# Tile scheduling mode for the whole kernel: timeline-simulated scheduling replaced by linearized program order

A Trainium2 kernel in Tile, reviewed for correctness before it was run.

## The reference

~~~python
import math
import jax, jax.numpy as jnp
from jax import lax
import numpy as np
D_MODEL = 1024
BATCH = 1
SEQ = 1024
DEPTH = 2
GRID_W = 64
CTX_LEN = 256
N_MIXERS = 2
HEAD_DIM = 64
N_HEADS = D_MODEL // HEAD_DIM
A_KV_HEADS = 4
A_GROUPS = N_HEADS // A_KV_HEADS
A_WINDOW = 128
A_BLOCK = 128
A_INNER = N_HEADS * HEAD_DIM
A_KV_DIM = A_KV_HEADS * HEAD_DIM
A_IN_DIM = 2 * A_INNER + 2 * A_KV_DIM
B_KH_MAX = 8
B_KW = 16
B_QW = 16
B_REG_W = 2 * B_KW
B_INNER = N_HEADS * HEAD_DIM
B_IN_DIM = 4 * B_INNER
ROPE_BASE = 10000.0
LN_EPS = 1e-5
NEG_INF = -1e30
DEEPNORM_ALPHA = (2.0 * DEPTH) ** 0.25
DEEPNORM_BETA = (8.0 * DEPTH) ** -0.25
N_LAYERS_A = (DEPTH + 1) // 2
N_LAYERS_B = DEPTH // 2
kernel_name = "hybrid_window_gqa_neighbourhood_diffusion_trunk"
def layer_norm(x, g, b):
    xf = x.astype(jnp.float32)
    mu = jnp.mean(xf, axis=-1, keepdims=True)
    var = jnp.mean(jnp.square(xf - mu), axis=-1, keepdims=True)
    y = (xf - mu) * lax.rsqrt(var + LN_EPS)
    return (y * g.astype(jnp.float32) + b.astype(jnp.float32)).astype(x.dtype)
def axial_rope_tables(n_tok):
    t = jnp.arange(n_tok)
    row = (t // GRID_W).astype(jnp.float32)
    col = (t % GRID_W).astype(jnp.float32)
    n_freq = HEAD_DIM // 4
    inv = ROPE_BASE ** (-jnp.arange(n_freq, dtype=jnp.float32) / n_freq)
    ang_r = row[:, None] * inv[None]
    ang_c = col[:, None] * inv[None]
    return (jnp.cos(ang_r), jnp.sin(ang_r), jnp.cos(ang_c), jnp.sin(ang_c))
def _rotate(x, cos, sin):
    a, b = jnp.split(x, 2, axis=-1)
    cos = cos[None, :, None, :].astype(x.dtype)
    sin = sin[None, :, None, :].astype(x.dtype)
    return jnp.concatenate([a * cos - b * sin, b * cos + a * sin], axis=-1)
def apply_axial_rope(x, rope):
    cos_r, sin_r, cos_c, sin_c = rope
    xr, xc = jnp.split(x, 2, axis=-1)
    return jnp.concatenate([_rotate(xr, cos_r, sin_r), _rotate(xc, cos_c, sin_c)], axis=-1)
def ctx_attention(q, k, v, sink):
    B, C = q.shape[0], q.shape[1]
    s = jnp.einsum('bqkgd,bckd->bkgqc', q, k).astype(jnp.float32) * (HEAD_DIM ** -0.5)
    if sink is not None:
        s_sink = jnp.broadcast_to(sink[None, :, :, None, None], s.shape[:-1] + (1,))
        p = jax.nn.softmax(jnp.concatenate([s, s_sink], axis=-1), axis=-1)[..., :C]
    else:
        p = jax.nn.softmax(s, axis=-1)
    o = jnp.einsum('bkgqc,bckd->bqkgd', p.astype(v.dtype), v)
    return o.reshape(B, C, -1)
def _split_a(p):
    return jnp.split(p, [A_INNER, A_INNER + A_KV_DIM, A_INNER + 2 * A_KV_DIM], axis=-1)
def mixer_a(u, uc, w_in, w_out, sink, rope, ctx_out):
    B, S, _ = u.shape
    C = uc.shape[1]
    scale = HEAD_DIM ** -0.5
    q, k, v, g = _split_a(u @ w_in)
    q = apply_axial_rope(q.reshape(B, S, N_HEADS, HEAD_DIM), rope).reshape(B, S, A_KV_HEADS, A_GROUPS, HEAD_DIM)
    k = apply_axial_rope(k.reshape(B, S, A_KV_HEADS, HEAD_DIM), rope)
    v = v.reshape(B, S, A_KV_HEADS, HEAD_DIM)
    qc, kc, vc, gc = _split_a(uc @ w_in)
    kc = kc.reshape(B, C, A_KV_HEADS, HEAD_DIM)
    vc = vc.reshape(B, C, A_KV_HEADS, HEAD_DIM)
    sink_l = sink.reshape(A_KV_HEADS, A_GROUPS).astype(jnp.float32)
    span = A_BLOCK + 2 * A_WINDOW
    pad = ((0, 0), (A_WINDOW, A_WINDOW), (0, 0), (0, 0))
    kp = jnp.pad(k, pad)
    vp = jnp.pad(v, pad)
    def block(bi):
        start = bi * A_BLOCK
        qb = lax.dynamic_slice_in_dim(q, start, A_BLOCK, axis=1)
        kb = lax.dynamic_slice_in_dim(kp, start, span, axis=1)
        vb = lax.dynamic_slice_in_dim(vp, start, span, axis=1)
        qi = start + jnp.arange(A_BLOCK)
        kj = start - A_WINDOW + jnp.arange(span)
        mask = (jnp.abs(qi[:, None] - kj[None, :]) <= A_WINDOW) & (kj >= 0)[None, :] & (kj < S)[None, :]
        s_lat = jnp.einsum('bqkgd,bjkd->bkgqj', qb, kb).astype(jnp.float32) * scale
        s_lat = jnp.where(mask, s_lat, NEG_INF)
        s_ctx = jnp.einsum('bqkgd,bckd->bkgqc', qb, kc).astype(jnp.float32) * scale
        s_sink = jnp.broadcast_to(sink_l[None, :, :, None, None], s_lat.shape[:-1] + (1,))
        p = jax.nn.softmax(jnp.concatenate([s_lat, s_ctx, s_sink], axis=-1), axis=-1)
        p_lat = p[..., :span].astype(v.dtype)
        p_ctx = p[..., span:span + C].astype(v.dtype)
        o = jnp.einsum('bkgqj,bjkd->bqkgd', p_lat, vb) + jnp.einsum('bkgqc,bckd->bqkgd', p_ctx, vc)
        return o.reshape(B, A_BLOCK, A_INNER)
    o = lax.map(block, jnp.arange(S // A_BLOCK))
    o = jnp.transpose(o, (1, 0, 2, 3)).reshape(B, S, A_INNER)
    y = (o * jax.nn.silu(g)) @ w_out
    if not ctx_out:
        return y, None
    oc = ctx_attention(qc.reshape(B, C, A_KV_HEADS, A_GROUPS, HEAD_DIM), kc, vc, sink_l)
    yc = (oc * jax.nn.silu(gc)) @ w_out
    return y, yc
def mixer_b(u, uc, w_in, w_out, rel_bias, ctx_out):
    B, S, _ = u.shape
    C = uc.shape[1]
    rows = S // GRID_W
    kh = min(B_KH_MAX, rows)
    scale = HEAD_DIM ** -0.5
    q, k, v, g = jnp.split(u @ w_in, 4, axis=-1)
    q = q.reshape(B, rows, GRID_W, N_HEADS, HEAD_DIM)
    k = k.reshape(B, rows, GRID_W, N_HEADS, HEAD_DIM)
    v = v.reshape(B, rows, GRID_W, N_HEADS, HEAD_DIM)
    qc, kc, vc, gc = jnp.split(uc @ w_in, 4, axis=-1)
    kc = kc.reshape(B, C, N_HEADS, HEAD_DIM)
    vc = vc.reshape(B, C, N_HEADS, HEAD_DIM)
    n_cb = GRID_W // B_QW
    c0 = np.arange(n_cb) * B_QW
    cs_blk = np.clip(c0 - B_KW // 2, 0, GRID_W - B_REG_W)
    key_col = cs_blk[:, None] + np.arange(B_REG_W)
    q_col = c0[:, None] + np.arange(B_QW)
    cs_q = np.clip(q_col - B_KW // 2, 0, GRID_W - B_KW)
    col_mask = (key_col[:, None, :] >= cs_q[:, :, None]) & (key_col[:, None, :] < cs_q[:, :, None] + B_KW)
    col_idx = np.clip(key_col[:, None, :] - q_col[:, :, None] + (B_KW - 1), 0, 2 * B_KW - 2)
    key_col = jnp.asarray(key_col, dtype=jnp.int32)
    col_idx = jnp.asarray(col_idx, dtype=jnp.int32)
    col_mask = jnp.asarray(col_mask)[:, :, None, :]
    bias_tab = rel_bias.astype(jnp.float32)
    def row_block(r):
        rs = jnp.clip(r - kh // 2, 0, rows - kh)
        q_r = lax.dynamic_index_in_dim(q, r, axis=1, keepdims=False).reshape(B, n_cb, B_QW, N_HEADS, HEAD_DIM)
        k_rows = lax.dynamic_slice_in_dim(k, rs, kh, axis=1)
        v_rows = lax.dynamic_slice_in_dim(v, rs, kh, axis=1)
        k_reg = k_rows[:, :, key_col]
        v_reg = v_rows[:, :, key_col]
        s = jnp.einsum('bnqhd,brnjhd->bhnqrj', q_r, k_reg).astype(jnp.float32) * scale
        row_idx = rs + jnp.arange(kh) - r + (B_KH_MAX - 1)
        bias = bias_tab[:, row_idx[:, None, None, None], col_idx[None]]
        s = s + jnp.transpose(bias, (0, 2, 3, 1, 4))[None]
        s = jnp.where(col_mask, s, NEG_INF).reshape(B, N_HEADS, n_cb, B_QW, kh * B_REG_W)
        s_ctx = jnp.einsum('bnqhd,bchd->bhnqc', q_r, kc).astype(jnp.float32) * scale
        p = jax.nn.softmax(jnp.concatenate([s, s_ctx], axis=-1), axis=-1)
        p_lat = p[..., :kh * B_REG_W].reshape(B, N_HEADS, n_cb, B_QW, kh, B_REG_W).astype(v.dtype)
        p_ctx = p[..., kh * B_REG_W:].astype(v.dtype)
        o = jnp.einsum('bhnqrj,brnjhd->bnqhd', p_lat, v_reg) + jnp.einsum('bhnqc,bchd->bnqhd', p_ctx, vc)
        return o.reshape(B, GRID_W, B_INNER)
    o = lax.map(row_block, jnp.arange(rows))
    o = jnp.transpose(o, (1, 0, 2, 3)).reshape(B, S, B_INNER)
    y = (o * jax.nn.silu(g)) @ w_out
    if not ctx_out:
        return y, None
    oc = ctx_attention(qc.reshape(B, C, N_HEADS, 1, HEAD_DIM), kc[:, :, :, :], vc, None)
    yc = (oc * jax.nn.silu(gc)) @ w_out
    return y, yc
def setup_inputs(seed: int = 0) -> dict:
    key = jax.random.key(seed)
    ks = jax.random.split(key, 14)
    f32 = jnp.float32
    d = D_MODEL
    return {
        "x": jax.random.normal(ks[0], (BATCH, SEQ, d), f32),
        "c": jax.random.normal(ks[1], (BATCH, d), f32),
        "ctx": jax.random.normal(ks[2], (BATCH, CTX_LEN, d), f32),
        "c_ctx": jax.random.normal(ks[3], (d,), f32),
        "w_ada": jax.random.normal(ks[4], (DEPTH, d, 3 * d), f32) * d ** -0.5,
        "b_ada": 0.01 * jax.random.normal(ks[5], (DEPTH, 3 * d), f32),
        "ln_g": 1.0 + 0.05 * jax.random.normal(ks[6], (DEPTH, d), f32),
        "ln_b": 0.02 * jax.random.normal(ks[7], (DEPTH, d), f32),
        "a_w_in": jax.random.normal(ks[8], (N_LAYERS_A, d, A_IN_DIM), f32) * d ** -0.5,
        "a_w_out": jax.random.normal(ks[9], (N_LAYERS_A, A_INNER, d), f32) * (A_INNER ** -0.5 * DEEPNORM_BETA),
        "a_sink": 0.5 * jax.random.normal(ks[10], (N_LAYERS_A, N_HEADS), f32),
        "b_w_in": jax.random.normal(ks[11], (N_LAYERS_B, d, B_IN_DIM), f32) * d ** -0.5,
        "b_w_out": jax.random.normal(ks[12], (N_LAYERS_B, B_INNER, d), f32) * (B_INNER ** -0.5 * DEEPNORM_BETA),
        "b_rel_bias": 0.5 * jax.random.normal(ks[13], (N_LAYERS_B, N_HEADS, 2 * B_KH_MAX - 1, 2 * B_KW - 1), f32),
    }
def reference(x, c, ctx, c_ctx, w_ada, b_ada, ln_g, ln_b, a_w_in, a_w_out, a_sink, b_w_in, b_w_out, b_rel_bias):
    S = x.shape[1]
    rope = axial_rope_tables(S)
    silu_c = jax.nn.silu(c)
    silu_cc = jax.nn.silu(c_ctx)
    h, hc = x, ctx
    for i in range(DEPTH):
        shift, scale, gate = jnp.split(silu_c @ w_ada[i] + b_ada[i], 3, axis=-1)
        shift_c, scale_c, gate_c = jnp.split(silu_cc @ w_ada[i] + b_ada[i], 3, axis=-1)
        ctx_out = i < DEPTH - 1
        u = h * (1.0 + scale[:, None, :]) + shift[:, None, :]
        uc = hc * (1.0 + scale_c) + shift_c
        j = i // N_MIXERS
        if i % N_MIXERS == 0:
            y, yc = mixer_a(u, uc, a_w_in[j], a_w_out[j], a_sink[j], rope, ctx_out)
        else:
            y, yc = mixer_b(u, uc, b_w_in[j], b_w_out[j], b_rel_bias[j], ctx_out)
        h = layer_norm(DEEPNORM_ALPHA * h + gate[:, None, :] * y, ln_g[i], ln_b[i])
        if ctx_out:
            hc = layer_norm(DEEPNORM_ALPHA * hc + gate_c * yc, ln_g[i], ln_b[i])
    return h
_drawn_inputs = setup_inputs
def setup_inputs(seed=0):
    import zlib
    import numpy as np
    out = dict(_drawn_inputs(seed))
    spreads = {}
    factors = {'b_ada': 8.0, 'a_sink': 34.269, 'b_rel_bias': 4.999, 'ctx': 2.826}
    for name, (base, spread) in spreads.items():
        noise = np.random.default_rng([zlib.crc32(name.encode()), seed]).standard_normal(out[name].shape)
        drawn = base * np.exp(spread * noise) if base else spread * noise
        out[name] = __import__('jax').numpy.asarray(drawn.astype(out[name].dtype))
    for name, factor in factors.items():
        out[name] = (out[name] * factor).astype(out[name].dtype)
    return out
~~~

## The kernel before

This version passed the check below.

Parts that the change does not touch are left out, as marked.

~~~python
import math
from contextlib import ExitStack, nullcontext
import ml_dtypes
import numpy as np
import concourse.bass as bass
import concourse.tile as tile
from concourse import bacc, mybir
from concourse.bass_utils import run_bass_kernel_spmd
F32 = mybir.dt.float32
F32R = mybir.dt.float32r
BF16 = mybir.dt.bfloat16
AF = mybir.ActivationFunctionType
ALU = mybir.AluOpType
PSUM = bass.MemoryType.PSUM
DRAM = bass.MemoryType.DRAM
P = 128
D = 1024
S = 1024
C = 256
T = S + C
NH = 16
KT = D // P
ALPHA = math.sqrt(2.0)
EPS = 1e-5
NEG = -1e30
SWAP = [(j + 16) % 32 for j in range(32)]
CHUNKS = ((0, 512), (512, 512), (1024, 256))
AHEAD_A, LIFT_A = 3, 80
AHEAD_B, LIFT_B = 3, 40
BARE_B = 108
SDOTS = (1, 3)
SEG = (7, 7, 7, 7, 7, 7, 6, 0)
# ... lines 33 to 37 left out
class Tokens:
    def __init__(self, pool, name):
        self.t = [
            [pool.tile([P, KT, n], F32R, tag=f"{x}{c}", bufs=1, name=f"{name}{x}{c}") for c, (_, n) in enumerate(CHUNKS)]
# ... lines 42 to 46 left out
class OutWeights:
    def __init__(self, pool, name):
        self.pool, self.name, self.t = pool, name, {}
    def half(self, nh):
        self.t[nh] = [self.pool.tile([P, KT, 512], F32R, tag=f"{x}{nh}", bufs=1, name=f"{self.name}{x}{nh}") for x in "hl"]
# ... lines 52 to 54 left out
def build(tc, i, out):
# ... lines 56 to 59 left out
    def pool(name, side="left", **kw):
        st = ExitStack()
        p = st.enter_context(tc.tile_pool(name=name, bufs=1, side=side, reuse_waits="tile", **kw))
        return p, st
    dr = es.enter_context(tc.tile_pool(name="dr", bufs=1, space=DRAM))
    ps = es.enter_context(tc.tile_pool(name="ps", bufs=1, space=PSUM))
    def psbig(name):
        return ps.tile([P, 1024], F32, tag="big", bufs=2, name=name)
    def psone(name):
        return ps.tile([P, 512], F32, tag="one", bufs=4, name=name)
    cp = es.enter_context(tc.tile_pool(name="cp", bufs=1, side="left"))
    ident = cp.tile([P, P], F32, name="ident")
    cT = cp.tile([P, KT, 2], F32, name="cT")
    dma(cT, i["cT"])
    dma(ident, i["ident"])
    bad = cp.tile([P, 48], F32, name="bad")
    dma(bad, i["bada"])
    lnc = cp.tile([P, 2, KT], F32, name="lnc")
    dma(lnc, i["lnc"])
    half = cp.tile([P, 1], F32, name="half")
    nc.vector.memset(half, -0.5)
    dcol = cp.tile([P, 32, 2], F32, name="dcol")
    colA = cp.tile([P, 2, KT], F32, name="colA")
    colB = cp.tile([P, 2, KT], F32, name="colB")
    kdA = dr.tile([2, 256, T], F32, name="kdA")
    vdA = dr.tile([T, 4, P], F32, name="vdA")
    ogd = [dr.tile([8, P, T], F32, name=f"ogd{l}") for l in range(2)]
    zdd = dr.tile([S, D], F32, name="zdd")
    qdB = [dr.tile([2, P, S], F32, name=f"qdB{p}") for p in range(8)]
    kdB = [dr.tile([2, P, T], F32, name=f"kdB{p}") for p in range(8)]
    vdB = [dr.tile([T, 4, P], F32, name=f"vdB{q}") for q in range(4)]
# ... lines 91 to 93 left out
    def raw_tile(name):
        return wp.tile([P, 512], F32, tag="wraw", bufs=2, name=name)
    class Weights:
# ... lines 97 to 107 left out
        def split(self, upto):
            while self.ns < min(upto, self.cap):
# ... lines 110 to 112 left out
                if 4 <= j < 8:
                    t = pp.tile([P, 2, 512], F32R, tag="wada", bufs=6, name=f"wv{j}")
                    hi, lo = t[:, 0], t[:, 1]
                else:
                    hi = wp.tile([P, 512], F32R, tag="whi", bufs=4, name=f"wh{j}")
                    lo = wp.tile([P, 512], F32R, tag="wlo", bufs=4, name=f"wl{j}")
# ... lines 119 to 132 left out
    NA = len(srcs)
# ... lines 134 to 195 left out
    def st_tile(pl):
        return pl.tile([P, 2, 512], F32R, tag="st", bufs=2, name="st")
# ... lines 198 to 208 left out
    def g_evac(pl, g):
        def evac(pt, t0, n):
            th = pl.tile([P, 512], F32, tag="ra", bufs=1, name="th")
# ... lines 212 to 233 left out
    def sm_first(pl, sc, width, bias, scale, init, name):
        s = Sub()
        s.w = width
        s.t = pl.tile([P, 641], F32, tag="s", bufs=3, name=f"s_{name}")
        s.m = pl.tile([P, 1], F32, tag="m", bufs=4, name=f"m_{name}")
        s.sum = pl.tile([P, 1], F32, tag="sum", bufs=4, name=f"sum_{name}")
        s.rs = pl.tile([P, 1], F32, tag="rs", bufs=4, name=f"rs_{name}")
# ... lines 241 to 256 left out
    def sm_transpose(s, order, pt, hl, name):
# ... lines 258 to 262 left out
        a = name[0] == "A"
        with lift(20 if a else 0):
            nc.scalar.copy(pt.hi[:, :n, hl, :], tv)
        with lift(60 if a else 0):
            nc.vector.tensor_tensor(pt.lo[:, :n, hl, :], tv, f32(pt.hi[:, :n, hl, :]), ALU.subtract)
    def pt_tile(pl, name):
        return Split(
            pl.tile([P, 5, 2, P], F32R, tag="pth", bufs=2, name=f"pth_{name}"),
            pl.tile([P, 5, 2, P], F32R, tag="ptl", bufs=2, name=f"ptl_{name}"),
        )
    def wo_piece(wo, src, j):
# ... lines 274 to 276 left out
        r = f32(wp.tile([P, 512], F32R, tag="whi" if j % 2 else "wlo", bufs=4, name=f"wor{j}"))
# ... lines 278 to 295 left out
    def og_split(pl, rs, tag):
        t = pl.tile([P, 2, KT, P], F32R, tag=tag, bufs=1, name="og")
# ... lines 298 to 304 left out
    def og_small(rs):
        o = []
        for r in rs:
            n = r.shape[1]
            h, l = (
                wp.tile([P, 512], F32R, tag=x, bufs=4, name="og")[:, : n * P].rearrange("p (k t) -> p k t", k=n)
# ... lines 311 to 316 left out
    HALVES = (slice(0, 512), slice(512, 1024))
# ... lines 318 to 330 left out
    def ln_stats(pl, st):
        mv = pl.tile([P, 2], F32, tag="mv", bufs=2, name="mv")
        rs = pl.tile([P, 2], F32, tag="rsd", bufs=2, name="rsd")
# ... lines 334 to 342 left out
    th0 = pp.tile([P, KT, 2], F32, name="th0")
    sil = pp.tile([P, KT, 2], F32, name="sil")
    zero = pp.tile([P, 512], BF16, name="zero")
    nc.vector.memset(zero, 0.0)
    wm = psone("warm")
    for _ in range(12):
        mm(wm, zero[:, 0:P], zero, start=True, stop=True)
    nc.scalar.activation(th0, cT, AF.Tanh, scale=0.5)
    nc.vector.scalar_tensor_tensor(sil, th0, 1.0, cT, ALU.add, ALU.mult)
    nc.vector.tensor_scalar(sil, sil, 0.5, None, ALU.mult)
    nc.vector.tensor_scalar(bad[:, 8:16], bad[:, 8:16], 1.0, None, ALU.add)
    cos = ap_.tile([P, S], F32, name="cos")
    sin = ap_.tile([P, S], F32, name="sin")
    msk = ap_.tile([P, 1152], BF16, name="msk")
    nsk = ap_.tile([P, NH], F32, name="nsk")
    adc = pp.tile([P, KT, 2, 2], F32, name="adc")
    def rope_evac(store, pl, bufs):
        def evac(pt, t0, n):
# ... lines 361 to 363 left out
            a = pl.tile([P, 512], F32, tag="ra", bufs=bufs, name="ra")
            b = pl.tile([P, 512], F32, tag="rb", bufs=bufs, name="rb")
# ... lines 366 to 378 left out
    scb = [dt.tile([P, D], F32, name=f"scb{v}") for v in range(2)]
# ... lines 380 to 387 left out
    def dot(t, v, acc, vec):
        if vec:
            o = dt.tile([P, D], BF16, tag="junk", bufs=1, name="junk")
            nc.vector.tensor_tensor_reduce(o, t, scb[v], 1.0, 0.0, ALU.mult, ALU.add, accum_out=acc)
        else:
            pr = dt.tile([P, D], F32, tag="prod", bufs=2, name="prod")
# ... lines 394 to 398 left out
    def mod_mm(kt):
        pa = ada[kt] = None if kt in SDOTS else psbig("ada")
        for x in (0, 1) if kt == 0 else () if kt in SDOTS else (1,):
            wt = pp.tile([P, KT, P], F32, tag="wada", bufs=6, name="wada")
# ... lines 403 to 406 left out
        for x in () if kt == 0 else (0, 1) if kt in SDOTS else (0,):
            wS[kt].append(pp.tile([P, D], F32, tag="wada", bufs=6, name="wada"))
# ... lines 409 to 412 left out
        raws[kt] = pp.tile([P, T], F32, tag="hraw", bufs=4, name="hraw")
# ... lines 414 to 465 left out
    dhalf = cp.tile([P, 24, 2], F32, name="dhalf")
# ... lines 467 to 471 left out
    def dot_half(h, j):
        def run():
            dot_sum()
            if j == 0:
                gh.clear()
                for v in range(2):
                    t = px.tile([P, 512], F32, tag=f"gh{v}", bufs=1, name="gh")
                    dma(t, bass.AP(i["cr"].tensor, v * D + h * 512, [[0, P], [1, 512]]))
                    th = px.tile([P, 512], F32, tag="gw", bufs=2, name="gth")
# ... lines 481 to 484 left out
            t = px.tile([P, 512], F32, tag="gw", bufs=2, name="gw")
            dma(t, i["wadaT"][j, :, h * 512 : (h + 1) * 512])
            o = ap_.tile([P, 512], F32, tag="ra", bufs=1, name="gj")
# ... lines 488 to 513 left out
    def q_store(p):
        def store(src, t0, n):
            if t0 == 0:
                for h in range(2):
                    qA[2 * p + h] = pq.tile([P, T], F32R, tag="qA", bufs=4, name=f"qA{2 * p + h}")
# ... lines 519 to 527 left out
    def gprojA(p):
        def gev(pt, t0, n):
            if t0 == 0:
                gA[p] = pq.tile([P, T], F32, tag="gA", bufs=2, name=f"gA{p}")
            g_evac(ap_, gA[p])(pt, t0, n)
        return proj_pieces(pos["Ag", p], uA, CHUNKS, gev)
    def k_load(kv, l):
        k = pq.tile([P, T], F32R, tag="kA", bufs=3, name=f"kA{kv}_{l}")
# ... lines 536 to 538 left out
    def v_loadA(kv):
        v = pq.tile([P, 10, P], F32R, tag="vA", bufs=2, name=f"vA{kv}")
# ... lines 541 to 548 left out
    def qkA(k):
# ... lines 550 to 568 left out
        hd = 2 * p + h
        with lift(LIFT_A):
            stA[k] = sm_first(px, sc[:, 512 - n : 768], n + 256, m, -0.125, nsk[:, hd : hd + 1], f"A{k}")
    def trA(k):
# ... lines 573 to 577 left out
    def pvA_fn(p, b, part):
# ... lines 579 to 589 left out
        if b % 2 == 1:
            tmp = px.tile([P, 2, P], F32, tag="otmp", bufs=1, name="otmp")
# ... lines 592 to 603 left out
    def att_steps(subs, qk, st, tr, pv, last_of_unit, costs, need, ahead, rise, split=False):
        seq = []
        n = len(subs)
        for k in range(-ahead, n + 2 + split):
            row = []
            def t_piece(k=k):
                if k + 1 < n:
                    with lift(rise(k)):
                        sm_second(st[k + 1])
                if k >= 0:
# ... lines 614 to 641 left out
    rowsA = att_steps(
        subsA, qkA, stA, trA, lambda k, x: pvA_fn(*subsA[k][:2], x), lambda k: subsA[k][2] == 1,
        (545, 545, 1090), needA, AHEAD_A, lambda k: LIFT_A, True,
    )
    k_load(0, 0)
# ... lines 647 to 650 left out
    for p in range(8):
# ... lines 652 to 664 left out
        else:
# ... lines 666 to 681 left out
            gts = up.tile([P, 2, D], F32, tag="l2", bufs=1, name="gates")
# ... lines 683 to 694 left out
    def u_from(b, zn):
        v = 1 if b >= 8 else 0
        tok = slice(b * P, (b + 1) * P)
        for hf in range(2):
            ks = slice(4 * hf, 4 * hf + 4)
            ut = oa.tile([P, 4, P], F32, tag="ut", bufs=1, name="ut")
# ... lines 701 to 723 left out
    for b in range(10):
        z = oa.tile([P, D], F32, tag="z", bufs=2, name="z")
# ... lines 726 to 742 left out
        st = oa.tile([P, 2, 6], F32, tag="stat", bufs=2, name="stat")
# ... lines 744 to 777 left out
    mskB = bp.tile([P, 2, 384], BF16, name="mskB")
    dma(mskB, i["maskB"])
    bias = [bp.tile([P, 2, 640], F32, name=f"bias{n}") for n in range(2)]
# ... lines 781 to 783 left out
    def gprojB(p):
        def gev(pt, t0, n):
            if t0 == 0:
                gB[p] = bp.tile([P, S], F32, tag="gB", bufs=2, name=f"gB{p}")
# ... lines 788 to 799 left out
    def head_load(h):
        p, a = h // 2, h % 2
        q = bp.tile([P, S], F32R, tag="qB", bufs=2, name=f"qB{h}")
# ... lines 803 to 805 left out
        for l in range(2):
            k = bp.tile([P, T], F32R, tag=f"kB{l}", bufs=2, name=f"kB{h}_{l}")
# ... lines 808 to 810 left out
        v = bp.tile([P, 10, P], F32R, tag="vB", bufs=2, name=f"vB{h}")
        dma(f32(v), vdB[h // 4][:, h % 4, :].rearrange("(t p) e -> p t e", p=P))
        vB[h] = v
    def e_load(h):
        e = bp.tile([P, 16, 31], F32, tag="er", bufs=2, name=f"er{h}")
# ... lines 816 to 833 left out
    def qkB(k):
# ... lines 835 to 846 left out
        b0 = 0 if 0 < j < 7 else 768 if j == 0 else 384
        with lift(LIFT_B if k >= BARE_B else 0):
            stB[k] = sm_first(bp, sc[:, 512 - n : 768] if j < 7 else sc[:, 256:768], n + 256, bt[:, b0 : b0 + n + 256], -1.0, None, f"B{k}")
    def trB(k):
        h, jp, r = subsB[k]
        if r == 0:
            t = bp.tile([P, 2, 5, 2, P], F32R, tag="pt", bufs=2, name=f"pt_B{k}")
# ... lines 854 to 859 left out
    def pvB_fn(h, jp):
# ... lines 861 to 877 left out
        tmp = bp.tile([P, 2, P], F32, tag="otmp", bufs=1, name="otmp")
# ... lines 879 to 894 left out
        fillB += kqvB(p)
        kqv_done.append(len(fillB))
        gp = gprojB(p)
        if p == 7:
            gp[8:] = [x for n, y in enumerate(gp[8:]) for x in (y, (400.0, lambda j=n: wo_piece(woB, i["wBo"], j)))]
        fillB += gp
        g_done.append(len(fillB))
    rowsB = att_steps(
        subsB, qkB, stB, trB, lambda k: pvB_fn(subsB[k][0], subsB[k][1]), lambda k: subsB[k][2] == 1,
        (545, 545, 1310), lambda k, kq: g_done[subsB[k][0] // 2], AHEAD_B, lambda k: LIFT_B if k >= BARE_B else 0,
    )
    def start_B():
        head_load(0)
    e_load(0)
    bias_make(0)
    e_load(1)
    gsil = bp.tile([P, D], F32, name="gsil")
    gwB = {}
    def gate_load(j, x):
        gwB[j, x] = bp.tile([P, 512], F32, tag="gwB", bufs=1, name=f"gwB{j}_{x}")
        if j < 0:
            if x == 0:
                dma(gsil, bass.AP(i["cr"].tensor, 0, [[0, P], [1, D]]))
        else:
            dma(gwB[j, x], i["wadaT"][24 + j][:, HALVES[x]])
    def gate_dot(j, x):
        t = gwB.pop((j, x))
        g, acc = gsil[:, HALVES[x]], dcol[:, 24 + j, 0:1]
        if j < 0:
            nc.scalar.activation(t, g, AF.Tanh, scale=0.5)
            nc.vector.scalar_tensor_tensor(g, t, 1.0, g, ALU.add, ALU.mult)
            return
        nc.vector.tensor_tensor_reduce(t, t, g, 0.5, acc if x else 0.0, ALU.mult, ALU.add, accum_out=acc)
        if j == KT - 1 and x:
            nc.vector.tensor_tensor(dcol[:, 24:32, 0], dcol[:, 24:32, 0], bad[:, 40:48], ALU.add)
    attB = [(0.0, start_B, kqv_done[0])]
    last = 0
    for n, row in enumerate(rowsB):
        ex = []
        if n < len(subsB):
            h, jp, r = subsB[n]
            if h == 14 and jp == 0 and r == 0:
                last = len(attB)
            if h <= KT and r == 1:
                ex.append((0.0, lambda h=h, x=jp // 2, f=gate_dot if jp % 2 else gate_load: f(h - 1, x)))
            if h + 1 < NH and r == 0:
                if jp == 1:
                    ex.append((0.0, lambda h=h: bias_make(h + 1)))
                if jp == 2:
                    ex.append((0.0, lambda h=h: head_load(h + 1), kqv_done[(h + 1) // 2]))
                    if h + 2 < NH:
                        ex.append((0.0, lambda h=h: e_load(h + 2)))
        attB += ex + row
    pre_cost = sum(f[0] for f in fillB[: kqv_done[0]])
    merge(attB[:last], fillB, lead=pre_cost + 35000.0)
    def grid_rows(t, b):
        return t.rearrange("(r c) d -> r c d", c=64)[:, 8 * b : 8 * b + 8, :]
    o7 = ub.tile([P, 2, S], F32R, tag="h2", bufs=1, name="o7")
    y0, o0, y1, o1 = [], [], [], []
    def og_first():
        o0.extend(og_split(ub, og_load(1, 0, 7), "l2"))
        y0.extend(psone(f"yB0_{nh}") for nh in range(2))
    def y_first(y, o, kt, nh):
        out_part(y, HALVES[nh], o, woB, (kt,))
    fill = [(0.3, lambda j=j: wo_piece(woB, i["wBo"], j)) for j in range(8, 16)]
    for n in range(14):
        fill.insert(2 * n if n < 7 else len(fill), (2.0, lambda n=n: y_first(y0, o0, n % 7, n // 7)))
    fill.append((1.0, lambda: o1.extend(og_small(og_load(1, 1, 7)))))
    att = attB[last:]
    merge(att[:30], [])
    og_first()
    merge(att[30:], fill)
    for nh in range(2):
        y1.append(psone(f"yB1_{nh}"))
        for kt in range(KT - 1):
            y_first(y1, o1, kt, nh)
    bp_st.close()
    ob, ob_st = pool("outB", "left")
    vecs = []
    for j in range(4):
        t = ob.tile([P, D], F32, name=f"vec{j}")
        dma(t, bass.AP(i["lnr"].tensor, j * D, [[0, P], [1, D]]))
        if j < 2:
            nc.gpsimd.tensor_scalar(t, t, ALPHA, 0.0, ALU.mult, ALU.add)
        vecs.append(t)
    for b in range(8):
        x = ob.tile([P, D], F32, tag="x", bufs=2, name="x")
        dma(x, grid_rows(zdd, b))
        tok = slice(b * P, (b + 1) * P)
        if 0 < b < 7:
            raw = og_load(1, b + 1, 7)
            on = og_split(ob, raw, "og") if b % 2 == 0 else og_split(ub, raw, "l2")
        nc.gpsimd.tensor_tensor(x, x, vecs[0], ALU.mult)
        nc.gpsimd.tensor_tensor(x, x, vecs[1], ALU.add)
        y = [y0, y1][b] if b < 2 else [psone(f"yB{b}_{nh}") for nh in range(3 if b == 7 else 2)]
        pairs = (o1 if b < 2 else o) + [(o7[:, 0, tok], o7[:, 1, tok])]
        cuts = (0, 512, 768, 1024) if b == 7 else (0, 512, D)
        parts = [slice(*c) for c in zip(cuts, cuts[1:])]
        for sl in parts:
            out_part(y, sl, pairs, woB, range(KT) if b > 1 else (KT - 1,))
        if b:
            o = on
        if b == 0:
            g1 = ob.tile([P, D], F32, name="g1")
            gate_rows(g1, dcol[:, 24:32, 0])
        z = ob.tile([P, D], F32, tag="z", bufs=3, name="z")
        st = ob.tile([P, 3, 6], F32, tag="stat", bufs=2, name="stat")
        for j, sl in enumerate(parts):
            nc.vector.tensor_tensor(z[:, sl], part_of(y, sl), g1[:, sl], ALU.mult)
            nc.vector.tensor_tensor(z[:, sl], z[:, sl], x[:, sl], ALU.add)
            nc.vector.bn_stats(st[:, j, :], z[:, sl])
        mv, rs = ln_stats(ob, st[:, : len(parts)])
        cuts = (0, 512, 1024) if b == 7 else (0, D)
        parts = [slice(*c) for c in zip(cuts, cuts[1:])]
        for sl in parts:
            nc.vector.scalar_tensor_tensor(z[:, sl], z[:, sl], mv[:, 0:1], vecs[2][:, sl], ALU.subtract, ALU.mult)
        for sl in parts:
            nc.vector.scalar_tensor_tensor(z[:, sl], z[:, sl], rs[:, 1:2], vecs[3][:, sl], ALU.mult, ALU.add)
            dma(grid_rows(out, b)[:, :, sl], z[:, sl])
    ob_st.close()
    ub_st.close()
    wp_st.close()
    es.close()
def halves(w):
    n = w.shape[1] // P
    return np.ascontiguousarray(w.reshape(2, 4, P, n, P).transpose(3, 0, 2, 1, 4)).reshape(n, 2, P, 512)
def quarters(w):
    n = w.shape[1] // 256
    return np.ascontiguousarray(w.reshape(4, 2, P, n, 256).transpose(3, 0, 2, 1, 4)).reshape(n, 4, P, 512)
def constants():
    t = np.arange(S)
    inv = (np.float32(10000.0) ** (-np.arange(16, dtype=np.float32) / np.float32(16))).astype(np.float32)
    cos, sin = np.zeros((P, S), np.float32), np.zeros((P, S), np.float32)
    for d in range(P):
        e = d % 64
        pos = (t // 64 if e < 32 else t % 64).astype(np.float32)
        ang = pos * inv[e % 16]
        cos[d] = np.cos(ang)
        sin[d] = np.sin(ang) * (-1.0 if e % 32 < 16 else 1.0)
    q, k = np.arange(P)[:, None], np.arange(P)[None]
    zero = np.zeros((P, P), np.float32)
    prev = np.where(k >= q, 0.0, NEG * 8).astype(np.float32)
    nxt = np.where(k <= q, 0.0, NEG * 8).astype(np.float32)
    mask_a = np.concatenate([prev, zero, nxt, zero, zero, prev, zero, zero, zero], 1)
    mask_b = np.zeros((P, 2, 3, 16, 8), np.float32)
    kr, kc = np.arange(16), np.arange(8)
    for r in range(16):
        rs = min(max(r - 4, 0), 8)
        okr = (kr >= rs) & (kr < rs + 8)
        for cq in range(8):
            for x in range(2):
                for d, okc in enumerate((kc >= cq, kc >= 0, kc < cq)):
                    okc = okc | (x == 1)
                    mask_b[r * 8 + cq, x, d] = np.where(okr[:, None] & okc[None], 0.0, NEG)
    bf16 = ml_dtypes.bfloat16
    return cos, sin, mask_a.astype(bf16), mask_b.reshape(P, 2, 384).astype(bf16)
def kernel(x, c, ctx, c_ctx, w_ada, b_ada, ln_g, ln_b, a_w_in, a_w_out, a_sink, b_w_in, b_w_out, b_rel_bias):
    x, c, ctx, c_ctx, w_ada, b_ada, ln_g, ln_b, a_w_in, a_w_out, a_sink, b_w_in, b_w_out, b_rel_bias = (
        np.asarray(a) for a in (x, c, ctx, c_ctx, w_ada, b_ada, ln_g, ln_b, a_w_in, a_w_out, a_sink, b_w_in, b_w_out, b_rel_bias)
    )
    h = np.concatenate([x[0], ctx[0]], 0)
    cos, sin, mask_a, mask_b = constants()
    cc = np.stack([c[0], c_ctx], 0)
    rel = np.zeros((NH, 32, 31), np.float32)
    rel[:, 8:23] = b_rel_bias[0][:, ::-1, ::-1]
    arrays = {
        "ident": np.eye(P, dtype=np.float32),
        "cT": cc.reshape(2, KT, P).transpose(2, 1, 0),
        "cr": cc,
        "bada": b_ada.reshape(48, P).T,
        "lnc": np.stack([ln_g[0], ln_b[0]], 0).reshape(2, KT, P).transpose(2, 0, 1),
        "lnr": np.stack([ln_g[0], ln_b[0], ln_g[1], ln_b[1]], 0),
        "wadaC": np.concatenate([w_ada[0][:, 1024:2048], w_ada[0][:, :P]], 1).reshape(KT, P, 9, P).transpose(2, 1, 0, 3),
        "wadaS": np.stack([w_ada[0][:, P:1024].T, w_ada[0][:, 1024 + P : 2048].T]).reshape(2, 7, P, D),
        "wadaT": np.concatenate([w_ada[0][:, 2048:].T, w_ada[1].T], 0).reshape(32, P, D),
        "hT": h.T.reshape(KT, P, T).transpose(1, 0, 2),
        "htok": h.reshape(10, P, D),
        "cos": cos,
        "sin": sin,
        "maskA": mask_a,
        "maskB": mask_b,
        "sink": np.broadcast_to(a_sink[0][None], (P, NH)),
        "rel": rel,
        "wAq": halves(a_w_in[0][:, 0:1024]),
        "wAk": halves(a_w_in[0][:, 1024:1280]),
        "wAv": quarters(a_w_in[0][:, 1280:1536])[0],
        "wAg": halves(a_w_in[0][:, 1536:2560]),
        "wAo": a_w_out[0].reshape(KT, P, D),
        "wBq": halves(b_w_in[0][:, 0:1024]),
        "wBk": halves(b_w_in[0][:, 1024:2048]),
        "wBv": quarters(b_w_in[0][:, 2048:3072]),
        "wBg": halves(b_w_in[0][:, 3072:4096]),
        "wBo": b_w_out[0].reshape(KT, P, D),
    }
    arrays = {k: np.ascontiguousarray(a) for k, a in arrays.items()}
    nc = bacc.Bacc("TRN2", target_bir_lowering=False, num_devices=1)
    ins = {
        k: nc.dram_tensor(f"in_{k}", a.shape, mybir.dt.from_np(a.dtype), kind="ExternalInput").ap() for k, a in arrays.items()
    }
    o = nc.dram_tensor("out_h", (S, D), F32, kind="ExternalOutput").ap()
    with tile.TileContext(nc, schedule_with_timeline_sim=True) as tc:
        build(tc, ins, o)
    r = run_bass_kernel_spmd(nc, [{f"in_{k}": a for k, a in arrays.items()}], core_ids=[0])
    return np.asarray(r.results[0]["out_h"]).reshape(1, S, D)
~~~

## The change

The kernel's body is already software-pipelined by hand: `att_steps` and `merge` interleave attention pieces with projection pieces, using look-ahead constants and priority lifts. The change hands that order to Tile as written, by opening the context with `linearize=True` instead of `schedule_with_timeline_sim=True`. Instructions then follow the order of the trace, while Tile still inserts the semaphores and assigns the slots. The arithmetic, tiles, DMAs and host-side layouts stay the same.

~~~diff
--- before.py
+++ after.py
@@ -1091,8 +1091,8 @@
     ins = {
         k: nc.dram_tensor(f"in_{k}", a.shape, mybir.dt.from_np(a.dtype), kind="ExternalInput").ap() for k, a in arrays.items()
     }
     o = nc.dram_tensor("out_h", (S, D), F32, kind="ExternalOutput").ap()
-    with tile.TileContext(nc, schedule_with_timeline_sim=True) as tc:
+    with tile.TileContext(nc, linearize=True) as tc:
         build(tc, ins, o)
     r = run_bass_kernel_spmd(nc, [{f"in_{k}": a for k, a in arrays.items()}], core_ids=[0])
     return np.asarray(r.results[0]["out_h"]).reshape(1, S, D)
~~~

## The check

The check is the build for the chip, then a run in the instruction-level simulator with its race detector on. The run must end, and the outputs must be finite and agree with the reference within bounds. The ways it can end:

A. it passes
B. a data race: two accesses to the same memory (SBUF, PSUM or DRAM) that nothing orders, a PSUM bank conflict among them
C. a semaphore race: a wait that different increments can meet, or an increment or clear that is not ordered with a wait and can change what the wait sees
D. deadlock or hang: instructions wait on each other for ever, whether the build finds the cycle, the simulator stops, or the run times out
E. NaN or inf turns up in an output or on the way
F. wrong values: finite, but they differ from the reference by more than the check allows
G. a read of memory that was never written or still holds another tile's data, or an access out of bounds
H. the build refuses the kernel: no space, an operand or instruction that the hardware rules do not allow, or a check of the builder such as low-precision accumulation
I. the chip stops the program with an error

## The review, before the run

Only the `TileContext` arguments change. Values, shapes, dtypes, access patterns and host arrays match the version that passed. The only new question is whether the traced order can run as a straight line.

**Races and semaphores.** Tile still derives every wait, and a stricter order adds edges and removes none. PSUM is 2 `big` slots of two banks and 4 `one` slots of one bank, eight banks as before. Safe.

**Numerics and uninitialised reads.** The same instructions run on the same operands with the same dependencies. Safe.

**Slots.** This is where order matters. A tile's slot comes free only after the last access to an earlier tile of its tag. A reordering scheduler can leave a first write waiting and run a later-traced reader. A linear order cannot: if tile n+bufs is first written before tile n's last reader in the trace, nothing can move, provided the tag's other slots are still held too.

Places that hold in trace order:
- Output loop: `l2` and `og` alternate, and each is rewritten only after the iteration that read it. `x` 2, `z` 3 and `stat` 2 rotate cleanly.
- `y0` and `y1` fill the four `one` slots. Block 2 asks for slots only after block 0's `z` has read `y0`. The three tiles of b == 7 follow the reads of blocks 5 and 6.
- `gwB`, bufs=1: load at jp 0 and 2, dot at jp 1 and 3.
- `er`, bufs=2: `bias_make(h + 1)` at jp 1 precedes `e_load(h + 2)` at jp 2.
- `s`, bufs=3 with look-ahead 3: fits if `tr(k)` precedes `st(k+3)` in a row, which the shown `t_piece` suggests.
- `qB` and `kB`: head h-1's last QK is sub 8h-1, in row 8h-1, before `head_load(h + 1)` at row 8h+4.

**`vB`, bufs=2, gets the least trust.**
- There are eight subs per head, so n = 8h + 2·jp + r. `head_load(h + 1)` is queued at jp == 2, r == 0, which is n = 8h+4.
- Rows start at k = -ahead with `AHEAD_B` = 3, so row n holds k = n-3.
- The loop `range(-ahead, n + 2 + split)` without split ends at k = n+1. That implies PV runs for unit k-2; a lag of one would need one row fewer.
- Head h-1's last PV (sub 8h-1) therefore sits at k = 8h+1, which is row 8h+4.
- `attB += ex + row` puts the load before that PV.
- For h = 1, the DMA into `vB[2]` is traced in row 12 ahead of `pvB_fn(0, 3)`, the last reader of `vB[0]`. Both slots are held by `vB[0]` and `vB[1]`.
- Under reordering the DMA simply waits. In a total order, the DMA waits for the slot, the slot for the PV, and the PV for the DMA.

**Layer A has the same shape.** `split=True` adds a row, so the second PV part appears to run at k-3. Unit 0 (subs 0 and 1) would then finish in row k = 4. `tr(4)` opens the third `pth`/`ptl` pair in that same row with bufs=2. If `t_piece` precedes the PV piece, this is a cycle that comes even earlier. `kA` with bufs=3 for two tiles per kv head, `gA` with bufs=2, and `gB` with bufs=2 fed by projections running ahead (`lead=pre_cost + 35000.0`), also look sized for a scheduler that can hold a write back.

**Doubts.** The bodies of `merge` and the row assembly are not shown. If `linearize` only orders each engine's own queue, or serialises an order that was already scheduled, the waiting DMA would not block the PE and the kernel would pass. An incompatibility between `linearize` and `reuse_waits="tile"` is possible but less likely.

Chances: A 22%, B 1%, C 1%, D 67%, E 1%, F 1%, G 1%, H 5%, I 1%.

Forecast: D

## The result

The version deadlocked.

~~~text
DeadlockException: Deadlock detected!
Tile ptl_A4_1289 (needed by I-1297, InstTensorTensor from kernel.py::267) is waiting for a slot of tag 'ptl' of pool 'attA2' (bufs=2); all of that tag's slots are held by ptl_A0_1162, ptl_A2_1215.
If the tiles on a line above must be live at the same time, raise bufs= for their tag or give some of them another tag.
  line 1095, in kernel: with tile.TileContext(nc, linearize=True) as tc:
~~~

## Why

**The fault.** The changed line is `with tile.TileContext(nc, linearize=True) as tc:`. It removes the scheduler's freedom to let a first write wait for its slot while later-traced work goes on. The kernel's slot counts rely on that freedom at `tag="ptl", bufs=2`.

**The waiter.** The message names `ptl_A4_1289`, needed by a tensor_tensor at line 267. Counting from the omission marker "lines 258 to 262", line 267 is `nc.vector.tensor_tensor(pt.lo[:, :n, hl, :], tv, f32(pt.hi[:, :n, hl, :]), ALU.subtract)` in `sm_transpose`. It is the first write of that tile, which is the `lo` half of its pair.

**The holders.** The names run A0, A2, A4, so each tile serves one unit of two subs, matching its `[P, 5, 2, P]` shape. `ptl_A4` is the third tile of a tag with two slots. It therefore needs `ptl_A0` to be released, and the message says `ptl_A0` and `ptl_A2` both still hold their slots.

**Code order.** The rows run over `range(-ahead, n + 2 + split)`, and `rowsA` passes `True` for `split`.
- The last row is k = n+2. The last sub is n-1, so a unit's second PV part appears to lie three rows after its last sub.
- Unit 0 ends with sub 1, so its last PV part falls in row k = 4.
- The transpose of sub 4, which opens `ptl_A4`, appears to be placed in row 4 as well, by the part of `t_piece` under `if k >= 0:`, whose lines are left out.
- On that reading, a unit's tile is in use through the very row in which the tile two units later is opened. Order within the row decides the matter.

The bodies of the row assembly and of `pvA_fn` are left out, so that inner order is inferred. In a total order, any reader of `ptl_A0` traced before I-1297 would already have run. The reader that remains must therefore come after it.

The line-267 write comes first and the last PV read of `ptl_A0` comes later. The write waits for the slot, the slot waits for that read, and the read waits for its place behind the write. With reordering allowed, the write waits while the PV matmuls run, which fits the earlier version's pass.

**Why `ptl` and not `pth`.** `pth` also has `bufs=2` and is written first, by `nc.scalar.copy(pt.hi[:, :n, hl, :], tv)`. The line-267 write reads `pt.hi`, and the message lists no waiting `pth` tile. `pth_A4` therefore seems to have had its slot, so `pth_A0`'s last reader would precede it. An earlier PV part reading the `hi` half for the last time would explain this, but those lines are left out.

**Rotation itself works.** `s` has `bufs=3`, and transposing sub 4 needs the fifth `s` tile. Slots of that tag had therefore very likely been recycled before the stop.

**Repair.** None is shown. Putting `schedule_with_timeline_sim=True` back in place of `linearize=True` gives exactly the earlier version, which passed. It removes the cause, because the waiting write no longer blocks the later read.

Two ways of keeping the linear order are not run:
- Raise `bufs=` of `ptl` to 3. One such tile is 5·2·128·4 = 5120 bytes per partition, and whether that fits is not shown.
- Trace unit k's last PV part before the transpose that opens the third tile.

Either may only move the stop to another tag. The `vB` order traced in the review was not reached.

**Not settled.** Two arguments changed at once, so no run separates adding `linearize` from dropping the timeline simulation. The mechanism points to `linearize`. How strictly it orders engines against one another is not shown.

## On a chip

The build stops with the exception, so no program reaches a chip and no harm there is shown. The cycle is between a slot and an imposed program order. Engines run separate instruction streams that meet only at semaphores (the Trainium skill, "Trainium Architecture — The Big Picture"), so whether the same order split into per-engine queues would hang is not settled by anything shown.

## The review in hindsight

The forecast D was right. The deciding step was the rule, "if tile n+bufs is first written before tile n's last reader in the trace, nothing can move", which applies here because all of the tag's slots were held. Applied to layer A, it gave "`tr(4)` opens the third `pth`/`ptl` pair in that same row with bufs=2", which matches the tile the message names. The review also said this cycle "comes even earlier" than the other one.

The emphasis did not match the place of the stop. The heading "`vB`, bufs=2, gets the least trust" went to a place that lies later in the kernel and was never reached, while the tag that actually stopped the build got a short paragraph after it. The `vB` count stays unconfirmed.

The review also treated `pth` and `ptl` as one pair. Only `ptl` appears in the message, so the two halves seem to be released at different times.

## What to carry to other kernels

When a change takes reordering away from the scheduler, recheck every tag's `bufs=` against trace order. Unless another slot of the tag is free, the first write of tile n+bufs must come after the last access to tile n, counted in rows and then within the row. A pipeline stage split into one more row can lengthen a tile's life by that row, and a slot count that worked because a write could wait may then close a cycle. Check tiles written together under separate tags one by one, since their last readers can differ.
